# A change to a kernel

A Trainium2 kernel in Tile for eight cores. Each change is traced through the code before it is run; then its result is given, and at the end why.

## The inputs

From the reference program:

~~~python
D_MODEL = 1024
BATCH = 1
SEQ = 512
DEPTH = 1
CHUNK = 64
EPS = 1e-6
A_HEADS = 8
A_DK = 128
A_DV = 256
CONV_W = 4
B_HEADS = 4
B_DK = 256
B_DV = 512
ROPE_BASE = 10000.0
D_FF = 4 * D_MODEL
A_QK = A_HEADS * A_DK
A_V = A_HEADS * A_DV
B_QK = B_HEADS * B_DK
B_V = B_HEADS * B_DV
IN_SIZES = (A_QK, A_QK, A_V, A_V, A_HEADS, A_HEADS, B_QK, B_QK, B_V, B_V, D_MODEL, D_MODEL)
D_IN = sum(IN_SIZES)
kernel_name = "hybrid_gdn_retention_sandwich_block"
_drawn_inputs = setup_float32
def setup_float32(seed: int = 0) -> dict:
    key = jax.random.key(0)
    ks = jax.random.split(key, 16)
    L = DEPTH
    def nrm(k, shape, fan_in):
        return jax.random.normal(k, shape, jnp.float32) * fan_in ** -0.5
    def gain(k, shape):
        return 1.0 + 0.05 * jax.random.normal(k, shape, jnp.float32)
    x = jax.random.normal(ks[0], (BATCH, SEQ, D_MODEL), jnp.float32)
    dt = jnp.exp(jax.random.uniform(ks[8], (L, A_HEADS), jnp.float32,
                                    minval=math.log(1e-3), maxval=math.log(1e-1)))
    dt_bias = dt + jnp.log(-jnp.expm1(-dt))
    a_log = jnp.log(jax.random.uniform(ks[9], (L, A_HEADS), jnp.float32, minval=1.0, maxval=16.0))
    return {
        "x": x,
        "norm_mix_pre": gain(ks[1], (L, D_MODEL)),
        "norm_mix_post": gain(ks[2], (L, D_MODEL)),
        "norm_mlp_pre": gain(ks[3], (L, D_MODEL)),
        "norm_mlp_post": gain(ks[4], (L, D_MODEL)),
        "w_in": nrm(ks[5], (L, D_MODEL, D_IN), D_MODEL),
        "conv_a": nrm(ks[6], (L, CONV_W, 2 * A_QK + A_V), CONV_W),
        "a_log": a_log,
        "dt_bias": dt_bias,
        "norm_a": gain(ks[7], (L, A_DV)),
        "norm_b": gain(ks[10], (L, B_V)),
        "w_br_a": nrm(ks[11], (L, A_V, D_MODEL), A_V),
        "w_br_b": nrm(ks[12], (L, B_V, D_MODEL), B_V),
        "w_out": nrm(ks[13], (L, D_MODEL, D_MODEL), D_MODEL),
        "w_up": nrm(ks[14], (L, D_MODEL, D_FF), D_MODEL),
        "w_down": nrm(ks[15], (L, D_FF, D_MODEL), D_FF),
    }
def setup_float32(seed=0):
    import zlib
    import numpy as np
    out = dict(_drawn_inputs(seed))
    spreads = {}
    factors = {}
    for name, (base, spread) in spreads.items():
        noise = np.random.default_rng([zlib.crc32(name.encode()), seed]).standard_normal(out[name].shape)
        drawn = base * np.exp(spread * noise) if base else spread * noise
        out[name] = __import__('jax').numpy.asarray(drawn.astype(out[name].dtype))
    for name, factor in factors.items():
        out[name] = (out[name] * factor).astype(out[name].dtype)
    return out
def setup_inputs():
    return {k: jnp.asarray(v).astype(jnp.bfloat16) for k, v in setup_float32(0).items()}
~~~

## The kernel

This version passes the check below. Parts that the changes do not touch are left out, as marked.

~~~python
import math
import ml_dtypes
import numpy as np
import concourse.bass as bass
from concourse import mybir
BF = mybir.dt.bfloat16
F32 = mybir.dt.float32
ACT = mybir.ActivationFunctionType
ALU = mybir.AluOpType
GROUP = [list(range(8))]
P = 128
T = 512
D = 1024
KT = 8
EPS = 1e-6
O_QA, O_KA, O_VA, O_ZA, O_BD = 0, 1024, 2048, 4096, 6144
O_QB, O_KB, O_VB, O_GB, O_GA, O_GBB = 6160, 7184, 8208, 10256, 12304, 13328
# ... lines 18 to 25 stand in the diff
def _shared_tables():
    idx = np.arange(P)
    eye = np.eye(P, dtype=np.float32)
# ... lines 29 to 32 left out
    while s < P:
# ... lines 34 to 36 left out
        levels.append((same & up & lo).astype(np.float32))
# ... lines 38 to 40 left out
    ang = inv[:, None] * np.arange(T, dtype=np.float32)[None, :]
# ... lines 42 to 44 left out
    bf = np.concatenate([eye, incl, strict] + levels + [np.cos(ang), np.sin(ang), blk] + fold, axis=1)
    return bf.astype(ml_dtypes.bfloat16)
def _core_tables():
    tab = np.zeros((8, P, 16 + T), np.float32)
# ... lines 49 to 57 left out
def kernel(tc, ins, outs):
# ... lines 59 to 64 left out
    pid = nc.partition_id()
    head = nc.snap(pid // 2)
# ... lines 67 to 74 left out
    ):
        def table(name):
            return tc.keep_in_program_order(nc.scalar.preload_act_table_set(name))
# ... lines 78 to 87 left out
        ident = idt[:]
        adt = cp.tile([P, 2, 8], BF, name="adt")
        core = cp.tile([P, 16 + T], F32, name="core")
        sel, pairm, mask = core[:, 0:8], core[:, 8:16], core[:, 16:]
        cv = ins["conv_a"][0]
        nc.gpsimd.dma_start(out=vst[32:40, :], in_=cv[:, bass.ds(pid * 128, 1152)].rearrange("t (a b) -> t a b", b=P)[:, 0:9:8, :])
        nc.gpsimd.dma_start(out=vst[40:48, :], in_=cv[:, bass.ds(pid * 256 + 2048, 256)].rearrange("t (a b) -> t a b", b=P))
        win = ins["w_in"][0].rearrange("(k p) c -> p k c", p=P)
        def load_w(name, off, n):
            t = wp.tile([P, KT, n], BF, name=name, tag=name)
            nc.sync.dma_start(out=t[:], in_=win[:, :, bass.ds(off, n)])
            return t
        w_bd = wp.tile([P, KT, 16], BF, name="w_bd")
        nc.sync.dma_start(out=w_bd[:], in_=win[:, :, O_BD : O_BD + 16])
        w_ka = load_w("w_ka", pid * 128 + O_KA, 128)
        nc.sync.dma_start(out=adt[:, 0, :], in_=ins["a_log"][0:1, :].broadcast_to([P, 8]))
        nc.sync.dma_start(out=adt[:, 1, :], in_=ins["dt_bias"][0:1, :].broadcast_to([P, 8]))
        nc.sync.dma_start(out=vst[48:50, :], in_=vrow("norm_a"))
        nc.sync.dma_start(out=vst[50:52, :], in_=ins["norm_b"][0, bass.ds(pid * 256, 256)].rearrange("(a b) -> a b", b=P))
        nc.sync.dma_start(out=core[:], in_=d_core[bass.ds(pid, 1), :, :].rearrange("o p s -> (o p) s"))
        bf = cp.tile([P, 9 * P], BF, name="bfc")
        nc.sync.dma_start(out=bf[:], in_=d_bf[:, P : 10 * P])
        incl_bf = bf[:, 0:P]
        lvl = [bf[:, (2 + i) * P : (3 + i) * P] for i in range(7)]
# ... lines 112 to 127 stand in the diff
        for hf in range(2):
            nc.sync.dma_start(out=xown[hf * 32 : hf * 32 + 32, :], in_=ins["x"][0, bass.ds(pid * 32 + hf * 256, 32), :])
        wq = cp.tile([P, 256], BF, name="wq")
        for q in range(4):
            nc.sync.dma_start(out=wq[32 * q : 32 * q + 32, :], in_=ins["norm_mlp_post"][0:1, q * 256 : (q + 1) * 256].broadcast_to([32, 256]))
        def load_rows(name, src, tag):
# ... lines 134 to 149 stand in the diff
            nc.sync.dma_start(out=t[:], in_=ins["w_up"][0, :, h * 256 : (h + 1) * 256].rearrange("(k p) c -> p k c", p=P))
            w_up.append(t)
        w_dn = [load_rows(f"w_dn{h}", ins["w_down"][0, h * 256 : (h + 1) * 256, :], ("w_qk", "w_vb")[h]) for h in range(2)]
# ... lines 153 to 158 left out
        id4 = ident.unsqueeze(1).broadcast_to([P, 4, P])
        fc = cp.tile([P, 4 * P], F32, name="fc")
        nc.gpsimd.tensor_copy(fc[:, 0 : 2 * P], bf[:, 0 : 2 * P])
        nc.gpsimd.tensor_copy(fc[:, 2 * P : 3 * P], ident)
        nc.gpsimd.tensor_copy(fc[:, 3 * P :], rot[:, 2 * T : 2 * T + P])
# ... lines 164 to 171 left out
        def rstd(dst, src, n):
            nc.scalar.activation(dst, src, ACT.Ln, bias=EPS, scale=1.0 / n)
# ... lines 174 to 176 left out
        def evac_x(h):
            c = slice(h * 256, h * 256 + 256)
            for jj in (0, 3, 1, 2):
                src = xps[h, jj]
# ... lines 181 to 201 left out
        with tc.manual_schedule(engines=MANUAL):
# ... lines 203 to 209 left out
            for h in range(2):
                for jj in range(4):
                    late = h == 1 and jj > 0
                    xps[h, jj] = (pj if late else sm).tile([P, 2, 256], F32, name=f"xps{h}{jj}", tag="pj" if late else "sm")
# ... lines 214 to 227 left out
            ps = pj.tile([P, 2, 256], F32, name="ps", tag="pj")
# ... lines 229 to 235 left out
        def g_proj(w, c0, done):
            ps = pj.tile([P, T], F32, name="ps", tag="pj")
            for k in range(KT):
                nc.tensor.matmul(ps[:], w[:, k, c0 : c0 + P], xnT[:, k, :], start=(k == 0), stop=(k == KT - 1))
                if k in (1, 3, 5):
                    yield
            done(ps)
            yield
        clock = [0, 0]
        queue = []
        def defer(n, fn):
            clock[1] += 1
            queue.append((clock[0] + n, clock[1], fn))
# ... lines 249 to 255 left out
        def pump(n):
            for _ in range(n):
                flush()
                next(fill, None)
                clock[0] += 1
        def conv_taps(taps, eng):
            dg = tp.tile([P, 4, P], BF, name="cdg")
# ... lines 263 to 265 left out
        def evac_raw(ps):
            raw = tp.tile([P, T + 4], BF, name="rawb")
            nc.vector.memset(raw[:, 0:4], 0.0)
            nc.scalar.copy(raw[:, 4:], ps[:])
            return raw
        def g_conv(raw, dg):
            acc = pj.tile([P, T], F32, name="ps", tag="pj")
            for j in range(4):
                nc.tensor.matmul(acc[:], dg[:, j, :], raw[:, j + 1 : j + 1 + T], start=(j == 0), stop=(j == 3))
                if j == 1:
                    yield
            e = tp.tile([P, T], F32, name="sil_e")
            nc.scalar.activation(e[:], acc[:], ACT.Tanh, scale=0.5)
            return acc, e
        def pool_conv(ps, w):
            acc = tp.tile([P, T], F32, name="vacc")
# ... lines 282 to 292 left out
        def silu2(dst, acc, e):
            nc.vector.scalar_tensor_tensor(dst, e[:], 1.0, acc[:], ALU.add, ALU.mult)
        def l2_sq(src2):
            sq = tp.tile([P, T], BF, name="sq")
            nc.scalar.activation(sq[:], src2, ACT.Square, scale=0.5)
            return sq
        def l2_sum(sq):
            ps = sm.tile([P, 4], F32, name="l2s", tag="sm")
            for n in range(4):
                nc.tensor.matmul(ps[:, n : n + 1], sq[:, n * P : (n + 1) * P], ones_bf[:, 0:1], start=True, stop=True)
            r = tp.tile([P, 4], F32, name="l2r")
            nc.vector.tensor_scalar(r[:], ps[:], EPS, None, ALU.add)
            r2 = tp.tile([P, 4], F32, name="l2r2")
            nc.gpsimd.tensor_tensor(r2[:], r[:], mhalf[:], ALU.pow)
            return r2
        def l2_diag(r2, scale):
            dg = tp.tile([P, 4, P], BF, name="l2d")
            for n in range(4):
                nc.vector.tensor_scalar(dg[:, n, :], ident, r2[:, n : n + 1], 0.5 * scale, ALU.mult, ALU.mult)
            return dg
        def l2_mul(dst, src2, dg):
            pb = sm.tile([P, T], F32, name="l2b", tag="sm")
            nc.tensor.matmul(pb[:], ones_bf[:], dg[:].rearrange("p a b -> p (a b)"), start=True, stop=True)
            nc.vector.tensor_tensor(dst, src2, pb[:], ALU.mult)
        kT = ap.tile([P, T], BF, name="kT")
        qT = ap.tile([P, T], BF, name="qT")
        kc = ap.tile([P, T], BF, name="kc", tag="kc")
        qc = ap.tile([P, T], BF, name="qc", tag="qc")
        vT = ap.tile([P, 2, T], BF, name="vT")
        qe = ap.tile([P, T], BF, name="qe")
        at = ap.tile([P, 4, P], BF, name="at")
        vbe = ap.tile([P, 4, 256], BF, name="vbe")
# ... lines 325 to 336 stand in the diff
        eT = ap.tile([P, T], F32, name="eT", tag="eT")
        hbeta = ap.tile([P, 4], F32, name="hbeta")
        ha = ap.tile([P, 2, 2, 256], BF, name="ha")
        hb = ap.tile([P, 2, 2, 256], BF, name="hb")
        hnab = cp.tile([P, 4], F32, name="hnab")
        def collective(stream, dst, src, **kw):
            with tc.collective(replica_groups=GROUP, shared_outs=[dst], sems=1, stream=stream) as cc:
                (recv,) = cc.sems
                inc = cc.remote_dma_broadcast_einops(dst, src, remote_sem=recv, **kw)
                cc.wait_inc(recv, inc, acquire=[dst])
        def filler():
            box = {}
            def gate_silu(dst):
                def fin(ps):
                    e = tp.tile([P, T], F32, name="sil_e")
                    nc.scalar.activation(e[:], ps[:], ACT.Tanh, scale=0.5)
                    def post():
                        silu2(dst, ps, e)
                    defer(2, post)
                return fin
            def conv_v(h):
                def fin(ps):
                    acc = pool_conv(ps, c_v[h])
                    box[h] = acc
                return fin
# ... lines 362 to 404 stand in the diff
                    for k in range(KT):
                        nc.tensor.matmul(ps[:], xnT[:, k, t * P : (t + 1) * P], w_vb[:, k, :], start=(k == 0), stop=(k == KT - 1))
                        if k == 3:
                            yield
                    nc.scalar.copy(vb[:, t, :], ps[:])
                    yield
            pT = {}
            def scores(hf):
                q1 = hf * 256 + 256
                for u in range(hf + 1):
                    ps = pj.tile([P, 2, 256], F32, name="ps", tag="pj")
                    ts = [(t, max(hf * 256, t * P)) for t in (2 * u, 2 * u + 1)]
                    for t, q0 in ts:
                        for k in range(2):
                            nc.tensor.matmul(ps[:, t - 2 * u, 0 : q1 - q0], kq[:, 1, k, t * P : (t + 1) * P], kq[:, 0, k, q0:q1], start=(k == 0), stop=(k == 1))
                    for t, q0 in ts:
                        pt = ap.tile([P, 256], BF, name=f"pT{hf}{t}")
                        nc.vector.tensor_tensor(pt[:, 0 : q1 - q0], ps[:, t - 2 * u, 0 : q1 - q0], mask[:, q0 - t * P : q1 - t * P], ALU.mult)
                        pT[hf, t] = pt
                    yield
            def attend(hf):
                q1 = hf * 256 + 256
                ps = pj.tile([P, 2, 256], F32, name="ps", tag="pj")
                for h in range(2):
                    for t in range(2 * hf + 2):
                        q0 = max(hf * 256, t * P)
                        nc.tensor.matmul(ps[:, h, q0 - hf * 256 :], vb[:, t, h * P : (h + 1) * P], pT[hf, t][:, 0 : q1 - q0], start=(t == 0), stop=(t == 2 * hf + 1), skip_group_check=True)
                sq = tp.tile([P, 2, 256], BF, name="sq")
                nc.scalar.activation(sq[:], ps[:], ACT.Square)
                for h in range(2):
                    nc.vector.scalar_tensor_tensor(hb[:, hf, h, :], ps[:, h, :], hnab[:, 2 + h : 3 + h], gsB[:, hf, h, :], ALU.mult, ALU.mult)
                ssb_s = ap.tile([P, 2], F32, name=f"ssb_s{hf}")
                ssb_r = ap.tile([P, 8, 2], F32, name=f"ssb_r{hf}")
                def sums():
                    ssb = sm.tile([P, 2], F32, name="ssb", tag="sm")
                    for n in range(2):
                        for h in range(2):
                            nc.tensor.matmul(ssb[:, n : n + 1], sq[:, h, n * P : (n + 1) * P], ones_bf[:, 0:1], start=(h == 0), stop=(h == 1))
                    nc.vector.tensor_copy(ssb_s[:], ssb[:])
                    collective(f"s{hf}", ssb_r[:], ssb_s[:], repeat="R p f -> S p R f")
                def rb_sum():
                    m = ap.tile([P, 2, 8], F32, name="ssb_m")
                    nc.vector.tensor_tensor(m[:], ssb_r[:].rearrange("p r n -> p n r"), pairm.unsqueeze(1).broadcast_to([P, 2, 8]), ALU.mult)
                    sb = ap.tile([P, 2], F32, name="ssb_p")
                    nc.vector.tensor_reduce(sb[:], m[:], mybir.AxisListType.X, ALU.add)
                    box["rb", hf] = pow_rstd(sb[:], 512.0, 2)
# ... lines 451 to 457 stand in the diff
                    for n, fn in ((2, sums), (6, rb_sum), (9, diag), (10, rb_mul)):
                        defer(n, fn)
                else:
                    b1_steps.extend((sums, rb_sum, diag, rb_mul))
                yield
            def gates(hf):
                def fin(ps):
# ... lines 465 to 482 stand in the diff
                    nc.tensor.transpose(vtps[:, n, h * P : (h + 1) * P], vT[:, h, n * P : (n + 1) * P], ident)
            for u in range(2):
                for n in range(2 * u, 2 * u + 2):
                    if n % 2:
                        nc.scalar.activation(vbe[:, n, :], vtps[:, n, :], ACT.Copy, scale=hbeta[:, n : n + 1])
                    else:
# ... lines 489 to 497 stand in the diff
                    nc.tensor.matmul(xo_ps[:, j, :], xown[:, j * P : (j + 1) * P], ident[0:64, 0:64], start=True, stop=True)
# ... lines 499 to 514 stand in the diff
        def pow_rstd(src, n, width):
            v = tp.tile([P, 4], F32, name="pw")
            nc.vector.tensor_scalar(v[:, 0:width], src, 1.0 / n, EPS, ALU.mult, ALU.add)
# ... lines 518 to 520 left out
        def row_diag(w, width):
            dg = tp.tile([P, 4, P], BF, name="l2d")
            for n in range(width):
                nc.vector.tensor_scalar(dg[:, n, :], ident, w[:, n : n + 1], None, ALU.mult)
            return dg
        def row_bcast(dg, width):
# ... lines 527 to 548 stand in the diff
            kps = pj.tile([P, T], F32, name="ps", tag="pj")
            for k in range(KT):
                nc.tensor.matmul(kps[:], w_ka[:, k, :], xnT[:, k, :], start=(k == 0), stop=(k == KT - 1))
            nc.vector.tensor_copy(vec[:, 8:52], v1ps[:, 8:52])
            taps["k"] = conv_taps(c_k, nc.vector)
# ... lines 554 to 556 left out
            nc.vector.tensor_reduce(hs[:, 0:2], tmp8[:], mybir.AxisListType.X, ALU.add)
            taps["q"] = conv_taps(c_q, nc.vector)
            nc.vector.tensor_scalar(hnab[:], vec[:, 48:52], 0.5, None, ALU.mult)
            raw = evac_raw(kps)
            bd = ap.tile([P, 4, 16], F32, name="bd")
            bps_ = pj.tile([P, 4, 16], F32, name="bps_", tag="pj")
# ... lines 563 to 571 left out
            nc.vector.tensor_reduce(bsel[:], bdm[:], mybir.AxisListType.X, ALU.add)
# ... lines 573 to 624 left out
            nc.scalar.activation(eT[:], eps_[:].rearrange("p a b -> p (a b)"), ACT.Exp)
            yield 2
            dgk = l2_diag(r2k, 1.0)
            dTb = ap.tile([P, 4, P], F32, name="dTb", tag="dTb")
            nc.vector.tensor_tensor(dTb[:], dT[:], bps[:], ALU.mult)
            yield 1
            l2_mul(kT[:], kc[:], dgk)
            done.add("kT")
            yield 2
            kkps = sm.tile([P, 4, P], F32, name="kkps", tag="sm")
            for n in range(4):
                nc.tensor.matmul(kkps[:, n, :], kT[:, n * P : (n + 1) * P], kT[:, n * P : (n + 1) * P], start=True, stop=True)
# ... lines 637 to 641 left out
            ktps = sm.tile([P, 4, P], BF, name="ktps", tag="sm")
            for n in range(4):
                nc.tensor.transpose(ktps[:, n, :], kT[:, n * P : (n + 1) * P], ident)
            kd = ap.tile([P, 4, P], BF, name="kd")
# ... lines 646 to 652 stand in the diff
            def mm4(ps, lhs, rhs):
                for n in range(4):
                    nc.tensor.matmul(ps[:, n, :], lhs[:, n, :], rhs[:, n, :], start=True, stop=True)
            X = tp.tile([P, 4, P], BF, name="X")
            XT = tp.tile([P, 4, P], BF, name="XT")
            yps = sm.tile([P, 4, P], F32, name="yps", tag="sm")
            for n in range(4):
                nc.tensor.matmul(yps[:, n, :], Ns[0][:, n, :], ident, start=True, stop=True)
            nc.vector.scalar_tensor_tensor(XT[:], Ns[0][:], -1.0, id4, ALU.mult, ALU.add)
            nc.vector.scalar_tensor_tensor(X[:], yps[:], -1.0, id4, ALU.mult, ALU.add)
            yield 2
            for i in range(1, 7):
                yps = sm.tile([P, 4, P], F32, name="yps", tag="sm")
                mm4(yps, Ns[i], X)
                W = tp.tile([P, 4, P], BF, name="W")
                nc.vector.scalar_tensor_tensor(W[:], yps[:], -1.0, id4, ALU.mult, ALU.add)
                yield 2
                if i < 6:
                    xps_ = sm.tile([P, 4, P], F32, name="xps_", tag="sm")
                    mm4(xps_, XT, W)
                    X = tp.tile([P, 4, P], BF, name="X")
                    nc.scalar.copy(X[:], xps_[:])
                xtps = sm.tile([P, 4, P], F32, name="xtps", tag="sm")
                mm4(xtps, W, XT)
                XT = tp.tile([P, 4, P], BF, name="XT")
# ... lines 678 to 683 stand in the diff
                nc.tensor.matmul(wps[:, n, :], kbe[:, n, :], XT[:, n, :], start=True, stop=True)
            wT = ap.tile([P, 4, P], BF, name="wT")
            nc.scalar.mul(wT[:], wps[:], -1.0)
            yield "vbe"
            S = None
            for n in range(4):
                c = slice(n * P, (n + 1) * P)
                vn_ps = sm.tile([P, 256], F32, name="vn_ps", tag="sm")
                nc.tensor.matmul(vn_ps[:], XT[:, n, :], vbe[:, n, :], start=True, stop=(S is None))
                if S is not None:
                    nc.tensor.matmul(vn_ps[:], wT[:, n, :], S[:], start=False, stop=True)
                vn = tp.tile([P, 256], BF, name="vn")
                (nc.scalar.copy if n else nc.vector.tensor_copy)(vn[:], vn_ps[:])
                yield 1
                Sn = None
                if n < 3:
                    s_ps = sm.tile([P, 256], F32, name="s_ps", tag="sm")
                    nc.tensor.matmul(s_ps[:], kd[:, n, :], vn[:], start=True, stop=True)
                    Sn = tp.tile([P, 256], BF, name="S")
                    if S is None:
                        nc.vector.tensor_copy(Sn[:], s_ps[:])
                    else:
                        nc.vector.scalar_tensor_tensor(Sn[:], S[:], ge[:, 8 + n : 9 + n], s_ps[:], ALU.mult, ALU.add)
                o_ps = sm.tile([P, 2, P], F32, name="o_ps", tag="sm")
                for h in range(2):
                    nc.tensor.matmul(o_ps[:, h, :], vn[:, h * P : (h + 1) * P], at[:, n, :], start=True, stop=(S is None))
                    if S is not None:
                        nc.tensor.matmul(o_ps[:, h, :], S[:, h * P : (h + 1) * P], qe[:, c], start=False, stop=True)
                for h in range(2):
                    nc.vector.scalar_tensor_tensor(og[:, n, h, :], o_ps[:, h, :], hnab[:, h : h + 1], gsA[:, h, c], ALU.mult, ALU.mult)
                nc.scalar.activation(sqa[:, n], o_ps[:], ACT.Square)
                S = Sn
                yield 2
                if n % 2 == 1:
                    hf = n // 2
                    ssa = sm.tile([P, 2], F32, name="ssa", tag="sm")
# ... lines 720 to 722 left out
                    box[hf] = pow_rstd(ssa[:], 256.0, 2)
                    if hf == 0:
                        defer(3, lambda: a_out(0))
            yield 3
            a_out(1)
        def a_out(hf):
            dg = row_diag(box[hf], 2)
            defer(1, lambda: a_out2(hf, dg))
        def a_out2(hf, dg):
            n = 2 * hf
            pb = row_bcast(dg, 2)
# ... lines 734 to 751 stand in the diff
        fill = filler()
        with tc.manual_schedule(engines=MANUAL):
            for n in chain():
                if isinstance(n, str):
                    while n not in done:
# ... lines 757 to 763 stand in the diff
        hr = [ap.tile([P, 8, KT, 32], BF, name=f"hr{i}", tag=("og", "kq")[i]) for i in range(2)]
        ln2 = ap.tile([P, 2], F32, name="ln2")
        s22 = ap.tile([P, 2], F32, name="s22")
        def bc(w):
            return w.unsqueeze(2).broadcast_to([P, KT, 32])
# ... lines 769 to 792 stand in the diff
            nc.vector.tensor_tensor(t1[:], mps[:], bc(v_mix_post), ALU.mult)
            t2 = tp.tile([P, KT, 32], F32, name="nt2", tag="rb")
            nc.vector.tensor_tensor(t2[:], t1[:], bc(v_mlp_pre), ALU.mult)
            yield
            nps = sm.tile([P, 32], F32, name="nps", tag="sm")
            for j in range(KT):
                nc.tensor.matmul(nps[:], ones_bf[:], sq[:, j, :], start=(j == 0), stop=(j == KT - 1))
            rr = tp.tile([P, 32], F32, name="nr")
            rstd(rr[:], nps[:], D)
            rb = rr[:].unsqueeze(1).broadcast_to([P, KT, 32])
            t3 = tp.tile([P, KT, 32], F32, name="nt3", tag="l2d")
            nc.vector.tensor_tensor(t3[:], t2[:], rb, ALU.mult)
            hx = tp.tile([P, KT, 32], BF, name="hx", tag="W")
            nc.vector.tensor_tensor(hx[:], t3[:], xw[:, :, ts], ALU.add)
            collective(f"h{hf}", hr[hf][:].rearrange("p r j t -> p r (j t)"), hx[:].rearrange("p j t -> p (j t)"), repeat="R p f -> S p R f")
            yield
            nc.vector.tensor_tensor(t1[:], t1[:], rb, ALU.mult)
            nc.vector.tensor_tensor(x1[:, :, ts], t1[:], xo[:, :, ts], ALU.add)
            yield
        def token_major(hf):
            ts = slice(hf * 32, hf * 32 + 32)
            ps = sm.tile([P, 256], F32, name="xtp", tag="sm")
# ... lines 815 to 819 left out
            junk = tp.tile([P, 256], BF, name="junk2", tag="vn")
            nc.scalar.activation(junk[:], ps[:], ACT.Square, accum_out=s1[:])
            yield
            tot = sm.tile([P, 1], F32, name="tot", tag="sm")
            nc.tensor.matmul(tot[:], blk_f, s1[:], start=True, stop=True)
            nc.scalar.activation(ln2[:, hf : hf + 1], tot[:], ACT.Ln, bias=EPS, scale=1.0 / D)
            nc.scalar.activation(s22[:, hf : hf + 1], ln2[:, hf : hf + 1], ACT.Exp, scale=-2.0)
            nc.vector.tensor_scalar(s22[:, hf : hf + 1], s22[:, hf : hf + 1], 1.0 / D, None, ALU.mult)
# ... lines 828 to 834 stand in the diff
                ps = pj.tile([P, 2, 256], F32, name="ps", tag="pj")
                for i in range(2):
                    for k in range(KT):
# ... lines 838 to 843 left out
                for i in range(2):
# ... lines 845 to 848 left out
                    ff.append(t)
            yield
            for b in range(2):
                pss = [pj.tile([P, 512], F32, name="ps", tag="pj") for _ in range(2)]
# ... lines 853 to 862 left out
        def final(hf):
            ps = sm.tile([P, 256], F32, name="fps", tag="sm")
            for b in range(2):
                for q in range(4):
                    nc.tensor.matmul(ps[32 * q : 32 * q + 32, :], fold[b], yrf[:, hf, b, q * 256 : q * 256 + 256], start=(b == 0), stop=(b == 1))
            s1 = tp.tile([P, 1], F32, name="s1")
            junk = tp.tile([P, 256], BF, name="junk2", tag="vn")
# ... lines 870 to 873 left out
            tot = sm.tile([P, 1], F32, name="tot", tag="sm")
# ... lines 875 to 878 left out
            os_ = tp.tile([P, 256], BF, name="os_", tag="S")
            nc.vector.scalar_tensor_tensor(os_[:], t1[:], sr[:], x1t[:, hf, :], ALU.mult, ALU.add)
            for u in range(2):
                collective(f"o{hf}{u}", or_[64 * u : 64 * u + 64, hf], os_[64 * u : 64 * u + 64, :], repeat="R p f -> S p R f")
                for q in range(2 * u, 2 * u + 2):
                    nc.sync.dma_start(
                        out=out[0, hf * 256 : hf * 256 + 256, q * 256 : q * 256 + 256].rearrange("(r t) f -> t r f", t=32),
                        in_=or_[32 * q : 32 * q + 32, hf])
            yield
# ... lines 888 to 903 stand in the diff
                elif callable(g_):
                    g_()
                else:
                    next(g_)
            assert "end" in done
~~~

## The check

Each version is built for the chip and then run in the instruction-level simulator with its race detector on. The run must end, and the outputs must be finite and agree with the reference within bounds. A version can fail by a data race, a semaphore race, a deadlock, NaN or inf, wrong values, a read of memory that it has not written, or a refusal by the build. The simulator fills memory that was never written with NaN and refuses most reads of bytes that still belong to an earlier tile. Tile gives a tile its slot at its first write; tiles of one tag take their slots in the order in which the code first writes them, while other ready work may be reordered; a deadlock over slots is found when the kernel is built.

## Change 1, to the kernel above

~~~diff
--- before.py
+++ after.py
@@ -18,8 +18,8 @@
 def input_shard_spec():
     c = ("core_a", "core_b", "hbm")
     return {
-        "w_br_a": (None, c, None),
-        "w_br_b": (None, c, None),
+        "w_br_a": (None, None, c),
+        "w_br_b": (None, None, c),
         "w_up": (None, None, c),
         "w_down": (None, c, None),
     }
@@ -112,16 +112,16 @@
         nc.sync.dma_start(out=vst[8:16, :], in_=vrow("norm_mix_post"))
         nc.sync.dma_start(out=vst[16:24, :], in_=vrow("norm_mlp_pre"))
         nc.sync.dma_start(out=vst[24:32, :], in_=vrow("norm_mlp_post"))
-        w_qa = load_w("w_qa", pid * 128 + O_QA, 128)
-        w_va = load_w("w_va", pid * 256 + O_VA, 256)
         w_qk = load_w("w_qk", qk_off, 256)
         rot = cp.tile([P, 2 * T + P + 64], BF, name="rot")
         nc.sync.dma_start(out=rot[:], in_=d_bf[:, 10 * P :])
         fold = [rot[:, 2 * T + P + 32 * b : 2 * T + P + 32 * b + 32] for b in range(2)]
         cos, sin = rot[:, 0:T], rot[:, T : 2 * T]
-        w_za = load_w("w_za", pid * 256 + O_ZA, 256)
+        w_qa = load_w("w_qa", pid * 128 + O_QA, 128)
+        w_va = load_w("w_va", pid * 256 + O_VA, 256)
         w_gb = load_w("w_gb", pid * 256 + O_GB, 256)
         w_vb = load_w("w_vb", pid * 256 + O_VB, 256)
+        w_za = load_w("w_za", pid * 256 + O_ZA, 256)
         w_ga = load_w("w_ga", pid * 128 + O_GA, 128)
         w_gg = load_w("w_gg", pid * 128 + O_GBB, 128)
         xown = cp.tile([64, D], BF, name="xown")
@@ -134,16 +134,14 @@
             t = wp.tile([P, 2, D], BF, name=name, tag=tag)
             nc.sync.dma_start(out=t[:], in_=src.rearrange("(k p) c -> p k c", p=P))
             return t
-        w_bra = []
-        for h in range(2):
-            t = wp.tile([P, 1, D], BF, name=f"w_bra{h}", tag=("w_ka", "w_qa")[h])
-            nc.sync.dma_start(out=t[:, 0, :], in_=ins["w_br_a"][0, h * P : (h + 1) * P, :])
-            w_bra.append(t[:, 0, :])
-        w_brb = load_rows("w_brb", ins["w_br_b"][0], "w_va")
-        w_brb = [w_brb[:, k, :] for k in range(2)]
-        w_out = wp.tile([P, KT, D], BF, name="w_out")
-        for h in range(2):
-            nc.sync.dma_start(out=w_out[:, 4 * h : 4 * h + 4, :], in_=ins["w_out"][0, 512 * h : 512 * h + 512, :].rearrange("(k p) c -> p k c", p=P))
+        def load_cols(src, tag):
+            t = wp.tile([P, 8, P], BF, name="w_br", tag=tag)
+            nc.sync.dma_start(out=t[:], in_=src.rearrange("(k p) c -> p k c", p=P))
+            return [t[:, k, :] for k in range(8)]
+        w_brb = load_cols(ins["w_br_b"][0, 0:1024, :], "w_ka") + load_cols(ins["w_br_b"][0, 1024:, :], "w_qa")
+        w_bra = wp.tile([P, 16, P], BF, name="w_bra", tag="w_va")
+        nc.sync.dma_start(out=w_bra[:], in_=ins["w_br_a"][0].rearrange("(k p) c -> p k c", p=P))
+        w_bra = [w_bra[:, k, :] for k in range(16)]
         w_up = []
         for h in range(2):
             t = wp.tile([P, KT, 256], BF, name=f"w_up{h}", tag=("w_gb", "w_za")[h])
@@ -325,12 +323,9 @@
         vb = ap.tile([P, 4, 256], BF, name="vb")
         gsB = ap.tile([P, 2, 2, 256], BF, name="gsB")
         gsA = ap.tile([P, 2, T], BF, name="gsA")
-        gate = ap.tile([P, 2, 8, 2, 32], BF, name="gate", tag="qbT")
-        gate_r = ap.tile([P, 2, 8, 2, 32], BF, name="gate_r")
+        gate = ap.tile([P, 2, 2, 256], BF, name="gate")
         og = ap.tile([P, 4, 2, P], F32, name="og")
         sqa = ap.tile([P, 4, 2, P], BF, name="sqa")
-        ysa = None
-        ysb = ap.tile([P, 2, 8, KT, 32], BF, name="ysb", tag="ysb")
         xo = ap.tile([P, KT, 64], F32, name="xo")
         xw = ap.tile([P, KT, 64], F32, name="xw")
         dT = ap.tile([P, 4, P], F32, name="dT", tag="dT")
@@ -362,43 +357,6 @@
             def silu_v(h):
                 box[2 + h] = tanh_half(box[h])
                 defer(1, lambda: silu2(vT[:, h, :], box[h], box[2 + h]))
-            yield from g_proj(w_qa, 0, lambda ps: box.update(q=evac_raw(ps)))
-            yield from g_proj(w_va, 0, conv_v(0))
-            acc, e = yield from g_conv(box["q"], taps["q"])
-            defer(2, lambda: silu2(qc[:], acc, e))
-            defer(3, lambda: box.update(sq=l2_sq(qc[:])))
-            defer(5, lambda: box.update(r2=l2_sum(box["sq"])))
-            defer(8, lambda: box.update(dg=l2_diag(box["r2"], 128.0**-0.5)))
-            defer(10, lambda: (l2_mul(qT[:], qc[:], box["dg"]), done.add("qT")))
-            yield
-            defer(2, lambda: silu_v(0))
-            rr = [tp.tile([P, T], BF, name=f"r{i}") for i in range(2)]
-            for i in range(2):
-                yield from g_proj(w_qk, i * P, lambda ps, i=i: nc.scalar.copy(rr[i][:], ps[:]))
-            qk = ap.tile([P, 2, T], BF, name="qk")
-            def rotary(i):
-                m0, m1, op = ((cos, sin, ALU.subtract), (sin, cos, ALU.add))[i]
-                a = tp.tile([P, T], BF, name="ra")
-                b = tp.tile([P, T], BF, name="rb")
-                nc.vector.tensor_tensor(a[:], rr[0][:], m0, ALU.mult)
-                nc.vector.tensor_tensor(b[:], rr[1][:], m1, ALU.mult)
-                nc.vector.tensor_tensor(qk[:, i, :], a[:], b[:], op)
-            def gather(i):
-                collective(f"qk{i}", qk_r[i][:], qk[:, i, :], repeat="R p f -> S p R f")
-                nc.sync.dma_start(out=kq[:, :, i, :], in_=qk_r[i][:, bass.ds(head * 2, 2), :])
-            defer(1, lambda: (rotary(0), gather(0)))
-            defer(3, lambda: (rotary(1), gather(1)))
-            yield from g_proj(w_va, P, conv_v(1))
-            defer(9, lambda: silu_v(1))
-            yield from g_proj(w_za, 0, gate_silu(gsA[:, 0, :]))
-            yield from g_proj(w_za, P, gate_silu(gsA[:, 1, :]))
-            assert "qT" in done and "kT" in done
-            aps = sm.tile([P, 4, P], F32, name="aps", tag="sm")
-            for n in range(4):
-                nc.tensor.matmul(aps[:, n, :], kT[:, n * P : (n + 1) * P], qT[:, n * P : (n + 1) * P], start=True, stop=True)
-            nc.vector.tensor_tensor(at[:], aps[:], dT[:], ALU.mult)
-            defer(1, lambda: (nc.vector.tensor_tensor(qe[:], qT[:], eT[:], ALU.mult), done.add("at")))
-            yield
             def vals(hf):
                 for t in (2 * hf, 2 * hf + 1):
                     ps = pj.tile([P, 256], F32, name="psv", tag="pj")
@@ -451,7 +409,7 @@
                 def rb_mul():
                     pb = row_bcast(box["rbd", hf], 2)
                     nc.vector.tensor_tensor(hb[:, hf], hb[:, hf], pb[:, 0:256].unsqueeze(1).broadcast_to([P, 2, 256]), ALU.mult)
-                    done.add(f"hb{hf}")
+                    land["b", hf] = gathered("b", hf, hb)
                 def diag():
                     box["rbd", hf] = row_diag(box["rb", hf], 2)
                 if hf == 0:
@@ -465,18 +423,48 @@
                     e = tanh_half(ps)
                     if hf == 1:
                         table("natural_log_exp_and_others")
-                    defer(2, lambda: nc.vector.tensor_scalar(
-                        gate[:, hf].rearrange("p s g t -> p g s t"), e[:].rearrange("p (g s t) -> p g s t", g=2, s=8), 0.5, 0.5, ALU.mult, ALU.add))
-                    defer(2, lambda: collective(f"g{hf}", gate_r[:, hf].rearrange("p r g t -> p r (g t)"), gate[:, hf].rearrange("p s g t -> p s (g t)"), rearrange="R p S f -> S p R f"))
+                    defer(2, lambda: nc.vector.tensor_scalar(gate[:, hf].rearrange("p g t -> p (g t)"), e[:], 0.5, 0.5, ALU.mult, ALU.add))
                 return g_proj_half([(w_ga, 0), (w_gg, 0)], hf, fin)
-            def branch_b(hf):
-                while f"hb{hf}" not in done:
-                    yield
-                yield from g_branch_out(w_brb, [hb[:, hf, k, :] for k in range(2)], "b", hf, ysb)
-                done.add(f"b{hf}")
             def gate_b(hf):
                 return g_proj_half([(w_gb, 0), (w_gb, P)], hf, gate_silu(gsB[:, hf].rearrange("p h t -> p (h t)")))
+            rr = [tp.tile([P, T], BF, name=f"r{i}") for i in range(2)]
+            for i in range(2):
+                yield from g_proj(w_qk, i * P, lambda ps, i=i: nc.scalar.copy(rr[i][:], ps[:]))
+            qk = ap.tile([P, 2, T], BF, name="qk")
+            def rotary(i):
+                m0, m1, op = ((cos, sin, ALU.subtract), (sin, cos, ALU.add))[i]
+                a = tp.tile([P, T], BF, name="ra")
+                b = tp.tile([P, T], BF, name="rb")
+                nc.vector.tensor_tensor(a[:], rr[0][:], m0, ALU.mult)
+                nc.vector.tensor_tensor(b[:], rr[1][:], m1, ALU.mult)
+                nc.vector.tensor_tensor(qk[:, i, :], a[:], b[:], op)
+            def gather(i):
+                collective(f"qk{i}", qk_r[i][:], qk[:, i, :], repeat="R p f -> S p R f")
+                nc.sync.dma_start(out=kq[:, :, i, :], in_=qk_r[i][:, bass.ds(head * 2, 2), :])
+                if i == 1:
+                    w_out.append(wp.tile([P, KT, D], BF, name="w_out"))
+                    for h in range(2):
+                        nc.sync.dma_start(out=w_out[0][:, 4 * h : 4 * h + 4, :], in_=ins["w_out"][0, 512 * h : 512 * h + 512, :].rearrange("(k p) c -> p k c", p=P))
+            defer(1, lambda: (rotary(0), gather(0)))
+            defer(3, lambda: (rotary(1), gather(1)))
+            yield from g_proj(w_qa, 0, lambda ps: box.update(q=evac_raw(ps)))
+            yield from g_proj(w_va, 0, conv_v(0))
+            acc, e = yield from g_conv(box["q"], taps["q"])
+            defer(2, lambda: silu2(qc[:], acc, e))
+            defer(3, lambda: box.update(sq=l2_sq(qc[:])))
+            defer(5, lambda: box.update(r2=l2_sum(box["sq"])))
+            defer(8, lambda: box.update(dg=l2_diag(box["r2"], 128.0**-0.5)))
+            defer(10, lambda: (l2_mul(qT[:], qc[:], box["dg"]), done.add("qT")))
+            yield
+            defer(2, lambda: silu_v(0))
+            yield from g_proj(w_va, P, conv_v(1))
+            defer(9, lambda: silu_v(1))
             yield from gate_b(0)
+            yield from vals(0)
+            yield from scores(0)
+            yield from attend(0)
+            yield from g_proj(w_za, 0, gate_silu(gsA[:, 0, :]))
+            yield from g_proj(w_za, P, gate_silu(gsA[:, 1, :]))
             vtps = sm.tile([P, 4, 256], BF, name="vtps", tag="sm")
             for n in range(4):
                 for h in range(2):
@@ -489,9 +477,13 @@
                         nc.vector.tensor_scalar(vbe[:, n, :], vtps[:, n, :], hbeta[:, n : n + 1], None, ALU.mult)
                 yield
             done.add("vbe")
-            yield from vals(0)
-            yield from scores(0)
-            yield from attend(0)
+            assert "qT" in done and "kT" in done
+            aps = sm.tile([P, 4, P], F32, name="aps", tag="sm")
+            for n in range(4):
+                nc.tensor.matmul(aps[:, n, :], kT[:, n * P : (n + 1) * P], qT[:, n * P : (n + 1) * P], start=True, stop=True)
+            nc.vector.tensor_tensor(at[:], aps[:], dT[:], ALU.mult)
+            defer(1, lambda: (nc.vector.tensor_tensor(qe[:], qT[:], eT[:], ALU.mult), done.add("at")))
+            yield
             def residual():
                 xo_ps = sm.tile([P, KT, 64], F32, name="xo_ps", tag="sm")
                 for j in range(KT):
@@ -499,16 +491,14 @@
                 nc.vector.tensor_copy(xo[:], xo_ps[:])
                 nc.gpsimd.tensor_tensor(xw[:], xo[:], v_mlp_pre.unsqueeze(2).broadcast_to([P, KT, 64]), ALU.mult)
                 yield
-            def rest():
-                for gen in (gates(0), gate_b(1), residual(), gates(1), scores(1), vals(1), attend(1)):
-                    yield from gen
-            others = rest()
-            while "hb0" not in done:
-                next(others)
-                yield
-            yield from branch_b(0)
-            yield from others
-            yield from branch_b(1)
+            yield from gates(0)
+            yield from residual()
+            yield from gate_b(1)
+            table("natural_log_exp_and_others")
+            yield from scores(1)
+            yield from vals(1)
+            yield from attend(1)
+            yield from gates(1)
             done.add("end")
             while True:
                 yield
@@ -527,22 +517,10 @@
             pb = sm.tile([P, T], F32, name="l2b", tag="sm")
             nc.tensor.matmul(pb[:, 0 : width * P], ones_bf[:], dg[:, 0:width, :], start=True, stop=True)
             return pb
-        def g_branch_out(w, src, nm, hf, ys):
-            for j in range(0, KT, 2):
-                ps = pj.tile([P, 2, 256], F32, name="ps", tag="pj")
-                for jj in range(2):
-                    for k in range(2):
-                        nc.tensor.matmul(ps[:, jj, :], w[k][:, (j + jj) * P : (j + jj + 1) * P], src[k], start=(k == 0), stop=(k == 1))
-                o = ys[:, hf, :, j : j + 2, :].rearrange("p s j t -> p j s t")
-                i = ps[:].rearrange("p j (s t) -> p j s t", s=8)
-                if j == 0 or (j == 4 and nm == "b"):
-                    nc.vector.tensor_copy(o, i)
-                else:
-                    nc.scalar.copy(o, i)
-                yield
-            if nm not in land:
-                land[nm] = ap.tile([P, 2, 8, KT, 32], BF, name=f"yr{nm}", tag=f"yr{nm}")
-            collective(f"{nm}{hf}", land[nm][:, hf].rearrange("p r j t -> p r (j t)"), ys[:, hf].rearrange("p s j t -> p s (j t)"), rearrange="R p S f -> S p R f")
+        def gathered(nm, hf, src):
+            dst = ap.tile([P, 8, 2, 256], BF, name=f"{nm}r{hf}", tag=("ysa", "qkr0", "ysb", "qkr1")[2 * (nm == "b") + hf])
+            collective(f"{nm}{hf}", dst[:].rearrange("p r k t -> p r (k t)"), src[:, hf].rearrange("p k t -> p (k t)"), repeat="R p f -> S p R f")
+            return dst
         def chain():
             v1ps = sm.tile([P, 52], BF, name="v1ps", tag="sm")
             nc.tensor.transpose(v1ps[:], vst[:], ident[0:52, 0:52])
@@ -646,7 +624,7 @@
             kbe = ap.tile([P, 4, P], BF, name="kbe")
             for i in range(4):
                 mask_level(i)
-            for n in range(4):
+            def decayed(n):
                 nc.scalar.activation(kd[:, n, :], ktps[:, n, :], ACT.Copy, scale=ge[:, 4 + n : 5 + n])
                 nc.scalar.activation(kbe[:, n, :], ktps[:, n, :], ACT.Copy, scale=bge[:, n : n + 1])
             yield 2
@@ -678,6 +656,8 @@
                 nc.scalar.copy(XT[:], xtps[:])
                 if i + 3 in (4, 5, 6):
                     mask_level(i + 3)
+                if 2 <= i <= 5:
+                    decayed(i - 2)
                 yield 2
             wps = sm.tile([P, 4, P], F32, name="wps", tag="sm")
             for n in range(4):
@@ -734,18 +714,13 @@
             nc.vector.tensor_tensor(
                 ha[:, hf].rearrange("p h (m t) -> p m h t", m=2), og[:, n : n + 2],
                 pb[:, 0:256].rearrange("p (m t) -> p m t", m=2).unsqueeze(2).broadcast_to([P, 2, 2, P]), ALU.mult)
-            gen = g_branch_out(w_bra, [ha[:, hf, k, :] for k in range(2)], "a", hf, ysa)
-            def step():
-                if next(gen, 0) != 0:
-                    defer(1, step)
-                else:
-                    done.add(f"a{hf}")
-            defer(2, step)
-        ysa = ap.tile([P, 2, 8, KT, 32], BF, name="ysa", tag="ysa")
-        qk_r = [ap.tile([P, 8, T], BF, name=f"qk_r{i}", tag=("yra", "yrb")[i]) for i in range(2)]
+            land["a", hf] = gathered("a", hf, ha)
+            done.add(f"a{hf}")
+        qk_r = [ap.tile([P, 8, T], BF, name=f"qk_r{i}", tag=f"qkr{i}") for i in range(2)]
         kq = ap.tile([P, 2, 2, T], BF, name="kq")
         box = {}
         land = {}
+        w_out = []
         b1_steps = []
         done = set()
         taps = {}
@@ -757,7 +732,7 @@
                         pump(1)
                 else:
                     pump(n)
-            while not {"a0", "b0"} <= done:
+            while not {"a0"} <= done:
                 pump(1)
         x1 = ap.tile([P, KT, 64], F32, name="x1", tag="dTb")
         x1t = ap.tile([P, 2, 256], F32, name="x1t", tag="eT")
@@ -769,24 +744,29 @@
         def mid(hf):
             ts = slice(hf * 32, hf * 32 + 32)
             mg = []
-            for g_, yr in ((0, land["a"]), (1, land["b"])):
-                ps = pj.tile([P, KT, 32], F32, name="ps", tag="pj")
-                for r in range(8):
-                    nc.tensor.matmul(ps[:], ident, yr[:, hf, r, :, :], start=(r == 0), stop=(r == 7))
-                m = tp.tile([P, KT, 32], F32, name=f"mg{g_}", tag=f"r{g_}")
-                nc.vector.tensor_tensor(m[:], ps[:], gate_r[:, hf, :, g_, :], ALU.mult)
+            for nm in ("ba", "ab")[hf]:
+                g_, w, src = (0, w_bra, land["a", hf]) if nm == "a" else (1, w_brb, land["b", hf])
+                ps = pj.tile([P, 256], F32, name="ps", tag="pj")
+                for k in range(16):
+                    nc.tensor.matmul(ps[:], w[k], src[:, k // 2, k % 2, :], start=(k == 0), stop=(k == 15))
+                    if k == 7:
+                        yield
+                m = tp.tile([P, 256], F32, name=f"mg{g_}", tag=f"r{g_}")
+                nc.vector.tensor_tensor(m[:], ps[:], gate[:, hf, g_, :], ALU.mult)
                 mg.append(m)
-                if g_ == 0:
+                if len(mg) == 1:
                     yield
-            mm = tp.tile([P, KT, 32], BF, name="mm", tag="X")
-            nc.vector.tensor_tensor(mm[:], mg[0][:], mg[1][:], ALU.add)
+            ml = tp.tile([P, 256], BF, name="ml", tag="vn")
+            nc.vector.tensor_tensor(ml[:], mg[0][:], mg[1][:], ALU.add)
+            mm = ap.tile([P, KT, 32], BF, name=f"mm{hf}")
+            collective(f"m{hf}", mm[:], ml[:].rearrange("p (s t) -> p s t", s=8), rearrange="R p S f -> S p R f")
             yield
             mps = sm.tile([P, KT, 32], F32, name="mps", tag="sm")
             for j in range(KT):
                 if j == 4:
                     yield
                 for k in range(KT):
-                    nc.tensor.matmul(mps[:, j, :], w_out[:, k, j * P : (j + 1) * P], mm[:, k, :], start=(k == 0), stop=(k == KT - 1))
+                    nc.tensor.matmul(mps[:, j, :], w_out[0][:, k, j * P : (j + 1) * P], mm[:, k, :], start=(k == 0), stop=(k == KT - 1))
             sq = tp.tile([P, KT, 32], BF, name="nsq", tag="XT")
             nc.scalar.activation(sq[:], mps[:], ACT.Square)
             t1 = tp.tile([P, KT, 32], F32, name="nt1", tag="ra")
@@ -828,7 +808,7 @@
             nc.vector.tensor_scalar(ln2[:, hf : hf + 1], ln2[:, hf : hf + 1], -1.0, None, ALU.mult)
             yield
         ysf = ap.tile([P, 2, 2, D], BF, name="ysf", tag="ysa")
-        yrf = ap.tile([P, 2, 2, D], BF, name="yrf", tag="yrb")
+        yrf = ap.tile([P, 2, 2, D], BF, name="yrf", tag="ysb")
         def mlp(hf):
             ff = []
             for f in range(0, 4, 2):
@@ -888,16 +868,14 @@
         def keep_warm(n):
             ps = sm.tile([P, T], F32, name="warm2", tag="sm")
             for _ in range(n):
-                nc.tensor.matmul(ps[:], ident, w_brb[0][:, 0:T], start=True, stop=True)
+                nc.tensor.matmul(ps[:], ident, w_out[0][:, 0, 0:T], start=True, stop=True)
             return iter([0])
         with tc.manual_schedule(engines=MANUAL):
             m, p = [mid(0), mid(1)], [mlp(0), mlp(1)]
             tk, fn = [token_major(0), token_major(1)], [final(0), final(1)]
-            while not {"a1"} <= done:
-                pump(1)
             step1 = lambda: b1_steps.pop(0)()
-            for g_ in (m[0], -6, m[0], -1, m[0], step1, m[0], m[1], m[0], step1, 4, step1, step1, -5, m[0],
-                       p[0], p[0], p[0], m[1], p[0], m[1], m[1], p[0], m[1], p[0], p[0], p[0], tk[0], m[1], tk[0], 2,
+            for g_ in (-4, m[0], m[0], m[0], m[0], -6, m[0], m[0], -1, step1, m[0], m[1], m[1], step1, -2, step1, step1, -3,
+                       p[0], p[0], p[0], p[0], m[1], m[1], p[0], p[0], m[1], m[1], p[0], m[1], p[0], tk[0], m[0], m[1], tk[0], 2,
                        p[1], tk[1], p[1], tk[1], p[1], fn[0], p[1], fn[0], p[1], p[1], p[1], p[1], fn[1], fn[1]):
                 if isinstance(g_, int):
                     keep_warm(g_) if g_ > 0 else pump(-g_)
~~~

### Trace

1. Hunks in order.
 - Shard spec: `w_br_a`, `w_br_b` go from row shards to column shards; each core holds [2048, 128].
 - Load order: `w_qa`, `w_va`, `w_za` move later on the sync queue.
 - Branch weights: `load_cols` fills [P,8,P] tiles in tags `w_ka`, `w_qa`; `w_bra` [P,16,P] takes tag `w_va`; the `w_out` load leaves this place.
 - Tiles: `gate` becomes [P,2,2,256] with its own tag; `gate_r`, `ysb`, and `ysa = None` go.
 - Filler: rotary first, then q, v, gate_b(0), vals, scores, attend, then za, vtps, aps. `rb_mul` now calls `gathered`.
 - `gather(1)` allocates and loads `w_out`.
 - Tail of filler: new order, an extra `table(...)`.
 - `gathered` replaces `g_branch_out`; tags `ysa`, `qkr0`, `ysb`, `qkr1`.
 - Chain: `decayed(n)` spread over i = 2..5.
 - `a_out2` gathers `ha`; `qk_r` tags become `qkr0/1`; `w_out = []`.
 - The loop waits on `a0` only.
 - `mid` does 16-deep matmuls, gating, and a `m{hf}` exchange.
 - `yrf` takes tag `ysb`; the final schedule list changes.

2. Weight shapes. `ins["w_br_b"][0, 0:1024, :]` is [1024,128]; `"(k p) c -> p k c"` gives [128,8,128], the tile shape. Tag `w_ka` holds `w_ka` [P,8,128] (2048 B), tag `w_qa` the same. `w_bra` is 16·128·2 = 4096 B, equal to `w_va` [P,8,256] = 4096 B. No growth. `w_br` under two tags with one name is only a name.

3. Does the order of slot reuse on the sync queue form a cycle? The `w_ka`-tag load waits on the `kps` matmuls reading `w_ka` (chain's first work). The `w_qa`-tag load waits on `g_proj(w_qa, 0)`, the `w_va`-tag load on `g_proj(w_va, P)`. On sync these sit before `w_up` (tags `w_gb`, `w_za`) and `w_dn` (`w_qk`, `w_vb`). The gather DMAs `nc.sync.dma_start(out=kq...)` are emitted later in code by `gather`. If the sync queue held strict code order, `kq` would wait behind `w_up` (which waits for `gate_b(1)`, the last reader of `w_gb`) and `w_dn1` (waits for `vals(1)`). `vals` needs no kq, but `scores(0)` does, and precedes `gate_b(1)` on the tensor queue. That would be a cycle, but the same shape stood before: kq's DMA after `w_up` in code, `gate_b(1)` after `scores(0)`. Whether sync belongs to `MANUAL` is left out; the loads stand outside the `manual_schedule` block, and other ready work may be reordered. The relation is unchanged in kind: before, `w_vb`'s last reader `vals(1)` also came after `scores(0)`. Now `w_out` moved inside `gather(1)`; its own tag, one first write, with no predecessor. It waits for no slot, and otherwise possibly on queue position after `kq`, whose wait is the collective. Fine.

4. Is `w_out` populated before use? `w_out.append` runs at `defer(3, ...)` in the filler; `w_out = []` is assigned before `fill = filler()`. The closure finds `w_out` in `kernel`'s scope. Readers are `w_out[0]` in `mid` and `keep_warm`, both in the final loop after `scores(0)` has been traced. Closed.

5. Names at run time in filler. `vals`, `scores`, `attend`, `gates`, `gate_b` are nested defs and all stand above the first use: `gate_b` before `rr`, `vals/scores/attend` above. `rr` tiles were previously made after q; tags `r0`, `r1`. `mid` reuses `r0/r1` as [P,256] F32 = 1024 B, equal to [P,512] BF. `vbe` in done: the chain yields "vbe" and pumps until present. Fine.

6. Assertion `"qT" in done and "kT" in done` before `aps`. Trips: qT is deferred 10 pumps past the conv; g_proj takes 4 yields each, so `g_proj(w_va,P)` 4, `gate_b(0)` some, vals 4, scores 1, attend 1, za 8, vtps 2: over 20. qT is closed. kT is added by the chain after its yields; chain lines before are left out. Now aps comes later in the filler (after rr 8, q 4, va 4, conv, va, gate_b, vals, scores, attend, za, vtps) than before, so more pumps have passed; a later place only helps kT. The first `while n not in done` wait is on "vbe" after kT. Other string yields are in left-out lines possibly; none is shown before kT.

7. Does the chain use `at` and `qe` before they are written? `o_ps` matmul reads `at[:, n, :]` after the `yield "vbe"`. Previously `at` was computed before `vbe` was marked; now `done.add("vbe")` precedes `aps`. On the "vbe" wait the driver stops pumping as soon as vbe is in done. Does anything wait for "at"? The printed chain, contiguous from `wT` through the `for n` loop to `yield 1`, has no `yield "at"`. So trace it: the filler's call reaching `done.add("vbe")` does not yield there; it runs straight on into the assert, the `aps` matmuls and `nc.vector.tensor_tensor(at...)`, then `defer(1, ...)` for `qe`, then yields.

8. Count this exactly. The last `u` yield (u = 1) returns; the next `next(fill)` adds vbe, emits `aps`, `at`, and defers qe with clock c+1 (clock is incremented after). Let clock be c in that pump; the queue entry is c+1; after, clock = c+1. The chain resumes if waiting: n=0: `vn_ps`, `vn`, `yield 1`. pump(1): flush at clock c+1 runs entries due at c+1 (flush is left out, due test presumably at or below clock), emitting `qe`. Then n=0's `o_ps` reads `at` (written) and `qe` only if S is not None (n ≥ 1). n=1 comes two more pumps later. So at and qe are both emitted before their readers even in the tightest case.

9. `eT` and `dT` for aps/qe: `eT` written in the chain before kT is done; `dT` likewise, and `dTb` reads it. `x1` uses tag `dTb`, `x1t` uses `eT`; created after the manual block in code, first written in `mid` and `token_major`, after `qe`. Closed.

10. gsA readers: `og` uses `gsA[:, h, c]` after vbe; `gate_silu` posts by defer(2). The second za projection ends with `done(ps); yield`; then vtps emission with its two u-yields, then the vbe call. Clock: fin in pump c, post entry c+2. u=0 in pump c+1, u=1 in pump c+2 (flush runs post), vbe in c+3. Written before. And `silu_v(1)` writes vT before vtps: defer(9) then 1 after; at least gate_b, vals 4, scores, attend, za 8 follow. Closed.

11. gathered tags. `land["b",0]` uses tag `ysb`, `("b",1)` uses `qkr1`, `("a",0)` `ysa`, `("a",1)` `qkr0`. Size: 8·2·256·2 = 8192 B; `qk_r` is 8·512·2 = 8192 B. The `ysa`/`ysb` slots were also 2·8·8·32·2 = 8192 B. `qk_r[1]` was last read by the kq DMA. For remote writing into a reused slot, other cores' readiness matters: core A may broadcast into core B's `br1` slot while B's kq DMA still reads `qk_r[1]`. The collective declares `shared_outs=[dst]`, the same mechanism by which `yra`/`yrb` were landed over `qk_r` before. Here the builder's ready signals carry it; the page mentions collective ready signals that peers wait for. Closed as far as printed lines reach.

12. `yrf` on tag `ysb` follows `land["b",0]`, `ysf` on `ysa` follows `land["a",0]`. Both are read only by `mid(0)`'s matmuls. `ysf` first written in `mlp(0)` after those. `hr[0]` on `og`, `hr[1]` on `kq`: hr[1] lands from mid(1) after scores(1) read kq. hr[0] is landed by mid(0)'s collective, so check that a_out2(1) is traced before it.

13. The final list. The loop now leaves on a0; a_out(1) follows after `yield 3`, inside the chain loop, so at loop end `a_out(1)` has been called and its `defer(1)` is pending. `-4` pumps four, so `land["a",1]` is emitted. `assert "end" in done` at the end. m[0] begins with "ba": needs `land["b",0]` by then: attend(0) happened long before, defer(10) passed. Good.
 m[0] yields: b's k==7 (1), after first m (2), a's k==7 (3), after collective (4), j==4 (5), after t2 (6), after collective h (7), end (8). m[0] occurrences: 4 in the start, 2 after −6, 1 after step1, 1 before tk[0] second: total 8. It first runs mm use at the fifth call, after the m0 collective. h0 is sent at the seventh, before p[0]. x1 is written at the eighth, after the first tk[0]. token_major's first call transposes a left-out operand, probably x1.

14. Order of tk[0] and m[0]: list is `p[0], tk[0], m[0], m[1], tk[0]`. The eighth m[0] call resumes after the "h" yield: the seventh call runs from the t2 yield to the yield after the collective; the eighth executes `x1[:, :, ts]` and yields. So x1 half 0 is written only after the first tk[0]. Recheck the count: list `-4, m0, m0, m0, m0, -6, m0, m0, -1, step1, m0, m1, m1, step1` gives 7 before p[0]. Are the yields 8? Call 1 ends k==7 of b; call 2 ends after the first `mg`, since `len(mg) == 1`; call 3 at k==7 of a; call 4 at the yield after collective; call 5 at j==4; call 6 after t2; call 7 after h; call 8 after x1. So yes, 8.
 In the old code: yields after g_ 0 (1), collectiveless mm (2), j==4 (3), t2 (4), h (5), x1 (6). Old m[0] count: m0, m0, m0, m0, m0 = 5 before p[0]... old list: `m[0], -6, m[0], -1, m[0], step1, m[0], m[1], m[0], step1, 4, step1, step1, -5, m[0]` is 6. So old x1 preceded tk[0]; now it does not.

15. What does tk[0]'s first call read? The printed part: `ps` named `xtp` [P,256], then lines left out, then `Square` of `ps` into `s1` and a yield. The rest of `token_major` up to its last yield is printed and writes neither `ps` nor `x1t`. `final` adds `x1t[:, hf, :]`, and `x1t` [P,2,256] matches the shape of `xtp` per half. The sum of squares of `ps`, normalised by `1.0 / D`, is the norm of the residual stream, which exists only as `x1` (`t1` and `hx` are local to `mid`). So the fill of `xtp` in the first call must read `x1[:, :, 0:32]`, though that line itself is left out.

16. Could the other half have given `x1` its slot? m[1] calls before tk[0]: 2 at the start list, then 2, 2, 1 = 7; its eighth call, which writes x1's half 1, also stands after tk[0]. So no write to `x1` has been emitted at all when tk[0] is first called. Tile derives dependencies from access history, so a read emitted first has no write to wait for; the tile has no slot yet either. tk[1] is fine: m[1]'s eighth call precedes it.

17. Remaining places. `b1_steps`: four steps, listed step1 once, once, twice: four; the last, `rb_mul`, sets `land["b",1]` before m[1] needs b (order "ab": m[1]'s first two calls use `a1`, its third is after). `decayed(0..3)` at i = 2..5 precede `kbe` in `wps`; `ktps` holds an `sm` slot across several `sm` allocations, whose count is left out, so a slot deadlock there cannot be settled. `keep_warm` reads `w_out[0][:, 0, 0:T]`, [P,512], legal. In `mid`, `ml` splits to [P,8,32] and `mm` is [P,8,32]: shapes agree.

18. Weighing. The chief finding is a count: `mid` went from six to eight yields, and the list calls m[0] only seven times before tk[0]. The read of `x1` then precedes every write of it in program order, on every schedule. The `ktps` slot question is only possible. The forecast is a read of memory never written, resting on the inference that `xtp` is filled from `x1`.

Verdict before the run: it reads memory that it has not written, or goes out of bounds (chance of passing: 14 in 100).

### Result

The version read memory that it had not written, or went out of bounds.

~~~text
concourse.bass_interp.WorkerFailure: Worker process crashed during simulation: 1 (exit code 1), 2 (exit code 1), 6 (exit code 1), 8 (exit code 1)
Worker 1 raised RuntimeError: Attempt to read data for sbuf tensor x1_1188 (id: 175) accessed memory that's potentially conflicting with
- dTb_580 (line 606, id: 92)
(The other workers' errors are in this exception's `raised`, and on stderr.)
~~~

## Trying a fix

Step 14, with step 16, found this fault. The message's `x1_1188` is `x1`, read at the first `tk[0]`; `dTb_580` is the earlier tile of its tag `dTb`, whose bytes `x1` had not yet taken. The eighth `m[0]` must come before that `tk[0]`.

~~~diff
--- before.py
+++ after.py
@@ -876,5 +876,5 @@
             step1 = lambda: b1_steps.pop(0)()
             for g_ in (-4, m[0], m[0], m[0], m[0], -6, m[0], m[0], -1, step1, m[0], m[1], m[1], step1, -2, step1, step1, -3,
-                       p[0], p[0], p[0], p[0], m[1], m[1], p[0], p[0], m[1], m[1], p[0], m[1], p[0], tk[0], m[0], m[1], tk[0], 2,
+                       p[0], p[0], p[0], p[0], m[1], m[1], p[0], p[0], m[1], m[1], p[0], m[1], p[0], m[0], tk[0], m[1], tk[0], 2,
                        p[1], tk[1], p[1], tk[1], p[1], fn[0], p[1], fn[0], p[1], p[1], p[1], p[1], fn[1], fn[1]):
                 if isinstance(g_, int):
~~~

The eighth `m[0]` call now writes `x1[:, :, 0:32]` before `tk[0]` reads it, and the eighth `m[1]` call already precedes `tk[1]`. No entry is added, and the lives of `nt1` and `nr` only shorten, so slots should hold as in the build that ran. The remaining risk is a fault later in the run, in the exchanges or their reused tags, that the crash hid. A pass is likely. Chance of passing: 82 in 100.

The patched version passed the check.

The run confirms that the eighth `m[0]` call, placed before the first `tk[0]`, cures the fault in the simulator; the patched version was not run on a chip. The tail of `mid(0)` already had to precede its reader, so no needless order is added and nothing of change 1 is given up. The same call could also stand anywhere between the seventh `m[0]` and that `tk[0]`, for example after `-3`, a placement that this run did not test.

## Why change 1 failed

The rule comes from the code and from how Tile tracks accesses: the call that holds a generator's write must be stepped before its reader is traced, for Tile cannot make a read wait for a write traced after it. Before change 1, `mid` had six yields and the list called `m[0]` six times before `p[0]`, which protected these lines.

By the code, a chip would be harmed: the read would take leftover bytes (not run).

The trace in hindsight. The verdict was right. Step 14 decided it by counting eight yields against seven `m[0]` calls before `tk[0]`; step 16 added that `m[1]` also stood at seven.

Step 15 rested on the left-out lines that fill `xtp`; the failing run confirms that `x1` is read. Steps 3, 6, 8 and 17 also leaned on unseen lines: the `MANUAL` list, the chain before kT, `flush`, and the `sm` slot count. Step 11 leaned on the builder's ready signals.

The patched version keeps the sync load order, the reuse of the `qkr` tags and the long-lived `ktps`, and it builds and passes, so those doubts are settled for the simulator.

To carry over. When a change adds or removes yields in a generator that a hand-written list steps, or reorders that list, recount the calls before each later reader and check that the call holding the write precedes it.
